# A change to a kernel

A Trainium2 kernel in raw Bass for eight cores. Each change is traced through the code before it is run; then its result is given, and at the end why.

## The inputs

From the reference program:

~~~python
D_MODEL = 1024
BATCH = 8
SEQ = 8192
DEPTH = 1
DEC_BATCH = 32
DEC_SEQ = 2048
PAST_LEN = 128
MIX_WIDTH = D_MODEL
W_A = MIX_WIDTH // 2
W_B = MIX_WIDTH - W_A
HEAD_DIM = 64
N_HEADS_A = W_A // HEAD_DIM
N_HEADS_B = W_B // HEAD_DIM
CONV_A = 3
CONV_B = 31
RMS_EPS = 1e-6
LN_EPS = 1e-5
IN_COLS = 4 * W_A + 3 * W_B
SPLITS = (W_A, 2 * W_A, 3 * W_A, 4 * W_A, 4 * W_A + W_B, 4 * W_A + 2 * W_B)
kernel_name = "hybrid_gated_conv_conformer_encoder"
def setup_inputs(seed: int = 0) -> dict:
    key = jax.random.key(seed)
    ks = jax.random.split(key, 16)
    f32 = jnp.float32
    D = D_MODEL
    x_prompt = jax.random.normal(ks[0], (BATCH, SEQ, D), f32)
    x_sample = jax.random.normal(ks[1], (DEC_BATCH, DEC_SEQ, D), f32)
    c_prompt = jax.random.normal(ks[2], (BATCH, D), f32)
    c_sample = jax.random.normal(ks[3], (DEC_BATCH, D), f32)
    norm_g = 1.0 + 0.02 * jax.random.normal(ks[4], (DEPTH, D), f32)
    w_ada = jax.random.normal(ks[5], (DEPTH, D, 3 * D), f32) * (D ** -0.5)
    b_ada = 0.02 * jax.random.normal(ks[6], (DEPTH, 3 * D), f32)
    w_in = jax.random.normal(ks[7], (DEPTH, D, IN_COLS), f32) * (D ** -0.5)
    conv_a_w = jax.random.normal(ks[8], (DEPTH, CONV_A, W_A), f32) * (CONV_A ** -0.5)
    conv_b_w = jax.random.normal(ks[9], (DEPTH, CONV_B, W_B), f32) * (CONV_B ** -0.5)
    conv_b_b = 0.02 * jax.random.normal(ks[10], (DEPTH, W_B), f32)
    ln_g = 1.0 + 0.02 * jax.random.normal(ks[11], (DEPTH, W_B), f32)
    ln_b = 0.02 * jax.random.normal(ks[12], (DEPTH, W_B), f32)
    w_out = jax.random.normal(ks[13], (DEPTH, MIX_WIDTH, D), f32) * (MIX_WIDTH ** -0.5)
    final_g = 1.0 + 0.02 * jax.random.normal(ks[14], (D,), f32)
    return {"x_prompt": x_prompt, "x_sample": x_sample, "c_prompt": c_prompt, "c_sample": c_sample,
            "norm_g": norm_g, "w_ada": w_ada, "b_ada": b_ada, "w_in": w_in,
            "conv_a_w": conv_a_w, "conv_b_w": conv_b_w, "conv_b_b": conv_b_b,
            "ln_g": ln_g, "ln_b": ln_b, "w_out": w_out, "final_g": final_g}
~~~

## The kernel

This version passes the check below. Parts that the changes do not touch are left out, as marked.

~~~python
import contextlib
import numpy as np
import concourse.bass as bass
import concourse.mybir as mybir
from concourse.bass_utils import run_bass_kernel_spmd
F32 = mybir.dt.float32
BF16 = mybir.dt.bfloat16
AF = mybir.ActivationFunctionType
ALU = mybir.AluOpType
D = 1024
NT = 512
INC = 3584
KB = 31
KA = 3
NQ = 8
UW = NT + 32
XW = NT + 4 * (NQ - 1)
RMS_EPS = 1e-6
LN_EPS = 1e-5
N_CORES = 8
SEQ_TILES = (16, 4, 4, 4, 4)
XBN = 6
N_CONST = 23
def build_nc(seq_tiles=SEQ_TILES):
    nseq = len(seq_tiles)
    n = sum(seq_tiles)
    tile_seq, tile_first, tile_last = [], [], []
    for s, cnt in enumerate(seq_tiles):
        for t in range(cnt):
            tile_seq.append(s)
            tile_first.append(t == 0)
            tile_last.append(t == cnt - 1)
    nc = bass.Bass("TRN2", target_bir_lowering=False)
    x_d = nc.dram_tensor("x", [n * NT, D], F32, kind="ExternalInput").ap()
    cT_d = nc.dram_tensor("cT", [D, nseq], F32, kind="ExternalInput").ap()
    ng_d = nc.dram_tensor("ngT", [128, 8], F32, kind="ExternalInput").ap()
    wada_d = nc.dram_tensor("w_ada", [D, 3 * D], F32, kind="ExternalInput").ap()
    bada_d = nc.dram_tensor("b_ada", [1, 3 * D], F32, kind="ExternalInput").ap()
    badaT_d = nc.dram_tensor("badaT", [128, 16], F32, kind="ExternalInput").ap()
    win_d = nc.dram_tensor("w_in", [D, INC], F32, kind="ExternalInput").ap()
    cbk_d = nc.dram_tensor("cbk", [128, 12], F32, kind="ExternalInput").ap()
    ca_d = nc.dram_tensor("caT", [128, 4 * KA], F32, kind="ExternalInput").ap()
    wsel_d = nc.dram_tensor("wsel", [128, 4 * 4 * NQ], F32, kind="ExternalInput").ap()
    cbb_d = nc.dram_tensor("cbbT", [128, 4], F32, kind="ExternalInput").ap()
    lng_d = nc.dram_tensor("lngT", [128, 4], F32, kind="ExternalInput").ap()
    lnb_d = nc.dram_tensor("lnbT", [128, 4], F32, kind="ExternalInput").ap()
    wout_d = nc.dram_tensor("w_out", [D, D], F32, kind="ExternalInput").ap()
    fg_d = nc.dram_tensor("fg", [1, D], F32, kind="ExternalInput").ap()
    y_d = nc.dram_tensor("y", [n * NT, D], F32, kind="ExternalOutput").ap()
    gate_d = nc.dram_tensor("gate_scratch", [nseq, D], F32).ap()
    with contextlib.ExitStack() as st:
        def sb(name, shape, dt):
            return st.enter_context(nc.sbuf_tensor(name, shape, dt))
        def ps(name, shape, dt):
            return st.enter_context(nc.psum_tensor(name, shape, dt))
        def sem(name):
            return st.enter_context(nc.semaphore(name))
        w_in_sb = sb("w_in_sb", [128, 8, INC], BF16)
        w_out_sb = sb("w_out_sb", [128, 8, D], BF16)
        WC = sb("WC", [128, 4, 4, NQ, 32], BF16)
        Bm = sb("Bm", [128, 128], BF16)
        Bn = sb("Bn", [128, 128], BF16)
        ident = sb("ident", [128, 128], BF16)
        gsT = sb("gsT", [128, 8, nseq], F32)
        shT = sb("shT", [128, 8, nseq], F32)
        fg_bc = sb("fg_bc", [128, D], F32)
        hraw = sb("hraw", [128, 8, NT], BF16)
        xs = [sb("xs%d" % i, [128, D], BF16) for i in range(2)]
        xt = sb("xt", [128, 32, 128], BF16)
        hT = sb("hT", [128, 8, NT], BF16)
        yT = [sb("yT%d" % i, [128, 8, NT], BF16) for i in range(3)]
        u_sb = [sb("u%d" % i, [128, 4, UW], BF16) for i in range(2)]
        X = sb("X", [128, 4, 4, XW], BF16)
        t1_sb = [sb("t1%d" % i, [128, 4, NT + 2], BF16) for i in range(2)]
        sqb = [sb("sq%d" % i, [128, NT], BF16) for i in range(3)]
        xb = [sb("xb%d" % i, [128, D], F32) for i in range(XBN)]
        TA = [sb("TA%d" % i, [128, NT], F32) for i in range(2)]
        TC = sb("TC", [128, NT], F32)
        TR = [sb("TR%d" % i, [128, NT], F32) for i in range(2)]
        vec = sb("vec", [128, 86], F32)
        pb = [ps("pb%d" % i, [128, NT], F32) for i in range(8)]
        CB, RB = pb[0:4], pb[4:8]
        CB0, RB0 = pb[4:8], pb[0:4]
        zq = [t[:] for t in sqb] + [xs[1][:, 0:NT]]
        bgate = sqb[0][:].bitcast(F32)
        scT = sqb[1][:].bitcast(F32).rearrange("p (k s) -> p k s", k=8)
        wsel = sqb[2][:].bitcast(F32)[:, 0:16 * NQ].rearrange("p (j g q) -> p j g q", j=4, g=4)
        t1f = t1_sb[1][:].rearrange("p j n -> p (j n)").bitcast(F32)
        identf, Cm = t1f[:, 0:128], t1f[:, 128:256]
        cT_sb = t1f[:, 256:256 + 8 * nseq].rearrange("p (k s) -> p k s", k=8)
        thc = t1f[:, 320:320 + 8 * nseq].rearrange("p (k s) -> p k s", k=8)
        dg, ngT, cbb = t1f[:, 400:432], t1f[:, 432:440], t1f[:, 456:460]
        badaT = t1f[:, 440:456].rearrange("p (t k) -> p t k", t=2)
        mod_sb, gsb = TC, sqb[2][:].bitcast(F32)
        ones = vec[:, 0:8]
        mhalf = vec[:, 8:12]
        caT = vec[:, 12:24]
        cbk = vec[:, 24:36]
        lng = vec[:, 36:40]
        lnb = vec[:, 40:44]
        cbs = vec[:, 44:48]
        dmy = vec[:, 48:50]
        ssA = vec[:, 50:54]
        msA = vec[:, 54:58]
        rsA = vec[:, 58:62]
        ssE = vec[:, 62:70]
        msE = vec[:, 70:78]
        rsE = vec[:, 78:86]
        wst = [yT[1][:].rearrange("p k n -> p (k n)").bitcast(F32),
               yT[2][:].rearrange("p k n -> p (k n)").bitcast(F32),
               w_out_sb[:, 0:4, :].rearrange("p k n -> p (k n)").bitcast(F32),
               w_out_sb[:, 4:8, :].rearrange("p k n -> p (k n)").bitcast(F32)]
        Xv = X[:].rearrange("p j g n -> p (j g n)").bitcast(F32)
        hv = hraw[:].rearrange("p k n -> p (k n)").bitcast(F32)
        yv = [t[:].rearrange("p k n -> p (k n)").bitcast(F32) for t in yT]
        gate_bc = hv[:, 0:D]
        def stage_of(kc, f):
            slot = (f + 1) % 3
            if kc < 4:
                return Xv[:, kc * D:(kc + 1) * D]
            if kc in (4, 7):
                return hv[:, D:2 * D]
            return yv[slot][:, D:2 * D] if kc == 5 else yv[slot][:, 0:D]
        hTv = hT[:].rearrange("p k n -> p (k n)").bitcast(F32)
        xtv = xt[:].rearrange("p k n -> p (k n)").bitcast(F32)
        x4 = xt[:].rearrange("p k n -> p (k n)").rearrange("p (q n) -> p q n", q=4)
        xblk = xt[:].rearrange("p (k a) n -> p k a n", a=4)
        sq_junk = [t[:].bitcast(BF16) for t in TR]
        s_const, s_cst2 = sem("const_made"), sem("const_late")
        s_th0, s_sct0, s_sct, s_sctz = sem("tanh_c"), sem("silu_c_half"), sem("silu_c"), sem("silu_c_zero")
        s_ld = {k: sem("ld_" + k) for k in ("cT", "ngT", "badaT", "wsel", "cbb", "caT", "cbk", "lng", "lnb", "fg")}
        s_wa = [sem("w_ada%d" % i) for i in range(4)]
        s_ldb = sem("b_gate")
        s_wi = [[sem("w_in%d_%d" % (b, k)) for k in range(4)] for b in range(7)]
        s_mod, s_modc, s_modt, s_gs0, s_gs, s_gt, s_gg, s_gst = (sem("mod_mm"), sem("mod_copy"), sem("mod_tr"), sem("gs_part"), sem("gs_made"),
                                                                sem("gate_mm"), sem("gate_add"), sem("gate_stored"))
        s_cbm, s_cbs, s_cbk, s_wcd, s_wcp = sem("cb_mm"), sem("cbs_made"), sem("cbk_half"), sem("wc_dve"), sem("wc_pool")
        s_xl = [sem("x_loaded%d" % b) for b in range(XBN)]
        s_yst = [sem("y_stored%d" % b) for b in range(XBN)]
        s_xll, s_ysl = [sem("xlast%d" % i) for i in range(4)], [sem("ylast%d" % i) for i in range(4)]
        s_sa, s_ms, s_ra, s_xs = sem("a_square"), sem("a_ms"), sem("a_rs"), sem("xs_made")
        s_xt, s_hr = sem("blocks_turned"), sem("hraw_moved")
        s_tp, s_hT = sem("pe_transposed"), sem("hT_made")
        s_mg, s_mv, s_ma, s_mc, s_mzb, s_mza, s_mb = (sem("mm_g"), sem("mm_v"), sem("mm_a"), sem("mm_c"), sem("mm_zb"), sem("mm_za"), sem("mm_b"))
        s_th, s_ai, s_gb, s_sz = sem("tanh_g"), sem("a_copied"), sem("gb_made"), sem("silu_za")
        s_u, s_uh, s_t1, s_t1h, s_ga = sem("u_made"), sem("u_halo"), sem("t1_made"), sem("t1_halo"), sem("ga_made")
        s_xf, s_cl0, s_cl = sem("X_filled"), sem("conv_tail_part"), sem("conv_tail")
        s_cap, s_ca = sem("conv_a_part"), sem("yA_made")
        s_cv, s_zc, s_ct, s_sq, s_vr, s_ln, s_rs, s_nm, s_so, s_yb = (sem("conv_done"), sem("z_copied"), sem("centred"), sem("squared"), sem("var_done"),
                                                                     sem("ln_var"), sem("rstd"), sem("normed"), sem("silu_z"), sem("yB_made"))
        s_dd, s_ad, s_sf, s_me, s_re, s_fs = sem("out_mm"), sem("res_added"), sem("y_squared"), sem("y_ms"), sem("y_rs"), sem("y_scaled")
        s_gl, s_fl, s_wo = sem("gate_bc"), [sem("wout_stage%d" % k) for k in range(8)], sem("w_out_made")
        order = []
        for i in range(n + 2):
            if i == 0:
                order += [("a", 0, q) for q in range(4)] + [("a", 1, q) for q in range(4) if n > 1]
            elif i < n - 1:
                order += [("a", i + 1, q) for q in range(4)]
            if 2 <= i and i - 2 < n - 1:
                order += [("d", i - 2, q) for q in range(4)]
        slot_of = {k: (m % XBN, m // XBN) for m, k in enumerate(order)}
        stores_before, freed = {}, {}
        for m, (kind, i, q) in enumerate(order):
            b = m % XBN
            if m >= XBN:
                pk, pi, pq = order[m - XBN]
                freed[(kind, i, q)] = (s_xs, 4 * pi + pq + 1) if pk == "a" else (s_yst[b], 16 * (stores_before[(pk, pi, pq)] + 1))
            stores_before[(kind, i, q)] = sum(1 for m2 in range(b, m, XBN) if order[m2][0] == "d")
        folds = {i: tile_seq[i - 1] for i in range(1, n + 1) if tile_first[i - 1]}
        fold_no = {i: k for k, i in enumerate(sorted(folds))}
        mm_blocks = {"g": 5, "v": 4, "a": 0, "c": 2, "zb": 6, "za": 3, "b": 1}
        whole_a = {i - 1 for i in folds} | {n - 2}
        def var_bank(c, j):
            if c == 0:
                return RB[j]
            return RB[((1, 2, 3, 1) if c == n - 1 else (1, 3, 1, 3))[j]]
        def out_bank(d, g):
            if d == n - 1:
                return RB[g % 4]
            return RB[((0, 0, 2, 3, 0, 1, 2, 3) if d == n - 2 else (0, 2, 0, 2, 0, 1, 2, 3))[g]]
        def tensor_program(pe):
            def strips(bank, kc, rhs_of, width, done):
                for g in range(4):
                    m = pe.matmul(bank[32 * g:32 * g + 32, 0:width], lhsT=scT[:, kc, :], rhs=rhs_of(g),
                                  start=(kc == 0), stop=(kc == 7), tile_position=(0, 32 * g))
                m.then_inc(done, 1)
            def transposes(kc, bank, half=0):
                pt = bank[:].bitcast(BF16)[:, half * NT:half * NT + NT]
                for sub in range(4):
                    m = pe.transpose(out=pt[:, sub * 128:(sub + 1) * 128], in_=x4[:, sub, kc * 128:(kc + 1) * 128], identity=ident[:])
                m.then_inc(s_tp, 1)
            def block0(name, banks, done):
                blk = mm_blocks[name]
                for kc in range(8):
                    pe.wait_ge(s_wi[blk][kc // 2], 16)
                    if name == "g":
                        pe.wait_ge(s_hT, kc + 1)
                    for j in range(4):
                        m = pe.matmul(banks[j][:], lhsT=w_in_sb[:, kc, blk * NT + j * 128:blk * NT + j * 128 + 128], rhs=hT[:, kc, :],
                                      start=(kc == 0), stop=(kc == 7))
                        if kc == 7:
                            m.then_inc(done, 1)
            def group(name, i, j, bank, done):
                col = mm_blocks[name] * NT + j * 128
                for kc in range(8):
                    if name == "g" and j == 0:
                        pe.wait_ge(s_hT, 8 * i + kc + 1)
                    m = pe.matmul(bank[:], lhsT=w_in_sb[:, kc, col:col + 128], rhs=hT[:, kc, :], start=(kc == 0), stop=(kc == 7))
                m.then_inc(done, 1)
            def out_group(d, g):
                bank = out_bank(d, g)
                sub, h = g // 2, g % 2
                for kc in range(8):
                    if g == 0 and kc < 4:
                        pe.wait_ge(s_ca, 4 * d + kc + 1)
                    elif g == 0:
                        pe.wait_ge(s_yb, 4 * d + kc - 3)
                    m = pe.matmul(bank[:], lhsT=yT[d % 3][:, kc, sub * 128:(sub + 1) * 128], rhs=w_out_sb[:, kc, h * NT:(h + 1) * NT],
                                  start=(kc == 0), stop=(kc == 7))
                m.then_inc(s_dd, 1)
            def conv(c, j, begun):
                nq = NQ - 1 if begun else NQ
                if begun:
                    pe.wait_ge(s_cl, 4 * c + j + 1)
                else:
                    pe.wait_ge(s_so, 4 * (c - 1) + j + 1)
                for q in range(nq):
                    for g in range(4):
                        m = pe.matmul(CB[j][32 * g:32 * g + 32, :], lhsT=WC[:, j, g, q, :], rhs=X[:, j, g, 4 * q:4 * q + NT],
                                      start=(q == 0 and not begun), stop=(q == nq - 1), tile_position=(0, 32 * g), skip_group_check=begun)
                m.then_inc(s_cv, 1)
            def centre(c, j):
                pe.wait_ge(s_zc, 4 * c + j + 1)
                pe.matmul(CB[j][:], lhsT=Bn[:], rhs=zq[j], start=False, stop=True, skip_group_check=True).then_inc(s_ct, 1)
            def var(c, j):
                bank = var_bank(c, j)
                pe.wait_ge(s_sq, 4 * c + j + 1)
                pe.matmul(bank[:], lhsT=Bm[:], rhs=zq[j], start=True, stop=True).then_inc(s_vr, 1)
# ... lines 239 to 390 left out
            def a_square(i, q):
                b, k = slot_of[("a", i, q)]
                act.wait_ge(s_xl[b], 16 * (k + 1))
                if i >= 1:
                    act.wait_ge(s_ms, i)
                if i >= 3:
                    act.wait_ge(s_yb, 4 * (i - 3) + 3 + q % 2)
                if q >= 2:
                    act.wait_ge(s_sa, 4 * i + q - 1)
                elif i >= 1:
                    act.wait_ge(s_sa, 4 * i)
                act.activation(out=sq_junk[q % 2], in_=xb[b][:], func=AF.Square, accum_out=ssA[:, q:q + 1]).then_inc(s_sa, 1)
            def ln_out(c, j):
                act.wait_ge(s_nm, 4 * c + (3, 4, 3, 4)[j])
                if c == 0 and j == 0:
                    act.wait_ge(s_ld["lng"], 16)
                    act.wait_ge(s_ld["lnb"], 16)
                if j >= 2:
                    act.wait_ge(s_yb, 4 * c + j - 1)
                act.activation(out=TR[j % 2][:], in_=CB[j][:], func=AF.Silu, scale=lng[:, j:j + 1], bias=lnb[:, j:j + 1]).then_inc(s_so, 1)
            def fin_square(d, q):
                act.wait_ge(s_ad, 8 * d + 2 * q + 2)
                if d == n - 1:
                    src = (hTv, xtv)[q // 2][:, (q % 2) * D:(q % 2 + 1) * D]
                else:
                    src = xb[slot_of[("d", d, q)][0]][:]
                act.wait_ge(s_xt, 4 * (min(d + 3, n - 1) - 1))
                if 4 * d + q >= 1:
                    act.wait_ge(s_sf, 4 * d + q)
                e = (4 * d + q) % 8
                act.activation(out=xs[0][:], in_=src, func=AF.Square, accum_out=ssE[:, e:e + 1]).then_inc(s_sf, 1)
# ... lines 422 to 434 left out
            def square(c, j):
                act.wait_ge(s_ct, 4 * c + j + 1)
                act.activation(out=zq[j], in_=CB[j][:], func=AF.Square, bias=cbs[:, j:j + 1], scale=1.0).then_inc(s_sq, 1)
            def rstd(c, j):
                act.wait_ge(s_vr, 4 * c + j + 1)
                if j >= 2:
                    act.wait_ge(s_nm, 4 * c + j - 1)
                elif c >= 1:
                    act.wait_ge(s_yb, 4 * (c - 1) + j + 3)
                if j < 2:
                    act.wait_ge(s_sa, 4 * min(c + 3, n))
                vbank = var_bank(c, j)
                act.activation(out=TR[j % 2][:], in_=vbank[:], func=AF.Ln, bias=LN_EPS, scale=1.0).then_inc(s_ln, 1)
                act.wait_ge(s_ln, 4 * c + j + 1)
                act.activation(out=TR[j % 2][:], in_=TR[j % 2][:], func=AF.Exp, scale=-0.5).then_inc(s_rs, 1)
            def pre_table(func, col):
                act.activation(out=dmy[:, col:col + 1], in_=ones[:, 0:1], func=func)
# ... lines 452 to 521 left out
            def ms_a(i):
                dve.wait_ge(s_sa, 4 * i + 4)
                if i >= 1:
                    dve.wait_ge(s_ra, i)
                dve.tensor_scalar(out=msA, in0=ssA, scalar1=1.0 / D, scalar2=RMS_EPS, op0=ALU.mult, op1=ALU.add).then_inc(s_ms, 1)
            def halo(i, bufs, w, made, done):
                cur_, prv = bufs[i % 2], bufs[1 - i % 2]
                dve.wait_ge(made, 4 * i + 4)
                if tile_first[i]:
                    m = dve.memset(cur_[:, :, 0:w], 0.0)
                else:
                    dve.tensor_copy(out=prv[:, :, NT + w:NT + 2 * w], in_=cur_[:, :, w:2 * w])
                    m = dve.tensor_copy(out=cur_[:, :, 0:w], in_=prv[:, :, NT:NT + w])
                if tile_last[i]:
                    m = dve.memset(cur_[:, :, NT + w:NT + 2 * w], 0.0)
                m.then_inc(done, 1)
# ... lines 538 to 569 left out
            def norm(c, j):
                dve.wait_ge(s_rs, 4 * c + j + 1)
                dve.scalar_tensor_tensor(out=CB[j][:], in0=CB[j][:], scalar=cbs[:, j:j + 1], in1=TR[j % 2][:],
                                         op0=ALU.add, op1=ALU.mult).then_inc(s_nm, 1)
            def rows(d, q):
                if d == n - 1:
                    return (hTv, xtv)[q // 2][:, (q % 2) * D:(q % 2 + 1) * D]
                return xb[slot_of[("d", d, q)][0]][:]
            def add(d, g):
                q, h = g // 2, g % 2
                bank = out_bank(d, g)
                dve.wait_ge(s_dd, 8 * d + g + 1)
                if h == 0 and d == n - 1:
                    dve.wait_ge(s_xll[q], 16)
                elif h == 0:
                    b, k = slot_of[("d", d, q)]
                    dve.wait_ge(s_xl[b], 16 * (k + 1))
                r = rows(d, q)[:, h * NT:(h + 1) * NT]
                dve.tensor_tensor(out=r, in0=bank[:], in1=r, op=ALU.add).then_inc(s_ad, 1)
            def fin_ms(d, q):
                e = (4 * d + q) % 8
                dve.wait_ge(s_sf, 4 * d + q + 1)
                dve.tensor_scalar(out=msE[:, e:e + 1], in0=ssE[:, e:e + 1], scalar1=1.0 / D, scalar2=RMS_EPS, op0=ALU.mult, op1=ALU.add).then_inc(s_me, 1)
            def fin_scale(d, q):
                e = (4 * d + q) % 8
                dve.wait_ge(s_re, 4 * d + q + 1)
                if d == 0 and q == 0:
                    dve.wait_ge(s_ld["fg"], 16)
                r = rows(d, q)
                dve.scalar_tensor_tensor(out=r, in0=r, scalar=rsE[:, e:e + 1], in1=fg_bc[:], op0=ALU.mult, op1=ALU.mult).then_inc(s_fs, 1)
            def modulate(i):
                s = tile_seq[i]
                dve.wait_ge(s_mb, 4 * i)
                dve.wait_ge(s_hr, 256 * (i - 1))
                for kc in range(8):
                    dve.tensor_scalar(out=hT[:, kc, :].rearrange("p (t r s) -> p t r s", t=4, r=4),
                                      in0=hraw[:, kc, :].rearrange("p (r t s) -> p t r s", r=4, t=4), scalar1=gsT[:, kc, s:s + 1], scalar2=shT[:, kc, s:s + 1],
                                      op0=ALU.mult, op1=ALU.add).then_inc(s_hT, 1)
            def turn_blocks(i, q):
                if q == 0 and i == 2:
                    dve.wait_ge(s_tp, 16)
                elif q == 0:
                    dve.wait_ge(s_hr, 256 * (i - 2))
                dve.wait_ge(s_xs, 4 * i + q + 1)
                dve.transpose(out=xt[:, :, 32 * q:32 * q + 32], in_=xs[q % 2][:]).then_inc(s_xt, 1)
            def modulate_bank(i, kc, bank, half=0):
                s = tile_seq[i]
                dve.wait_ge(s_tp, kc + 1 if i == 0 else 8 * i + 2 * (kc // 2) + 2)
                dve.tensor_scalar(out=hT[:, kc, :], in0=bank[:].bitcast(BF16)[:, half * NT:half * NT + NT], scalar1=gsT[:, kc, s:s + 1], scalar2=shT[:, kc, s:s + 1],
                                  op0=ALU.mult, op1=ALU.add).then_inc(s_hT, 1)
# ... lines 620 to 750 left out
                        norm(c, 2)
                        norm(c, 3)
                        add(d, 2)
                        conv_a(c, 3)
                        add(d, 3)
                        add(d, 4)
                        add(d, 5)
                        fin_ms(d, 0)
                        add(d, 6)
                        fin_ms(d, 1)
                        fin_scale(d, 0)
                        add(d, 7)
                        fin_scale(d, 1)
                        fin_ms(d, 2)
                elif c >= n:
                    for g in range(8):
                        add(d, g)
                        if g in (3, 5, 7):
                            fin_ms(d, (g - 3) // 2)
                        elif g in (4, 6):
                            fin_scale(d, (g - 4) // 2)
                    fin_scale(d, 2)
                    fin_ms(d, 3)
                    fin_scale(d, 3)
        def gpsimd_program(pool):
            made = [0]
            def const(op):
                made[0] += 1
                op.then_inc(s_const, 1)
            def again():
                pool.wait_ge(s_const, made[0])
            def mk_ident(t):
                const(pool.memset(t, 0.0))
                again()
                const(pool.affine_select(out=t, in_=t, compare_op=ALU.not_equal, fill=1.0, base=0, pattern=[[-1, 128]], channel_multiplier=1))
            def mk_block(t, val, diag=None):
                const(pool.memset(t, val))
                again()
                const(pool.affine_select(out=t[:, 0:64], in_=t[:, 0:64], compare_op=ALU.is_ge, fill=0.0, base=63,
                                         pattern=[[0, 64]], channel_multiplier=-1))
                const(pool.affine_select(out=t[:, 64:128], in_=t[:, 64:128], compare_op=ALU.is_ge, fill=0.0, base=-64,
                                         pattern=[[0, 64]], channel_multiplier=1))
                if diag is not None:
                    again()
                    const(pool.affine_select(out=t, in_=t, compare_op=ALU.not_equal, fill=diag, base=0, pattern=[[-1, 128]], channel_multiplier=1))
            def load_w_in(blk):
                for k2 in range(4):
                    pool.dma_start(out=w_in_sb[:, 2 * k2:2 * k2 + 2, blk * NT:(blk + 1) * NT],
                                   in_=win_d[k2 * 256:(k2 + 1) * 256, blk * NT:(blk + 1) * NT].rearrange("(k p) n -> p k n", p=128)).then_inc(s_wi[blk][k2], 16)
            def rs_a(i):
                pool.wait_ge(s_ms, i + 1)
                if i >= 1:
                    pool.wait_ge(s_xs, 4 * i)
                pool.tensor_tensor(out=rsA, in0=msA, in1=mhalf, op=ALU.pow).then_inc(s_ra, 1)
                pool.wait_ge(s_ra, i + 1)
                if i == 1:
                    pool.wait_ge(s_tp, 8)
                elif i >= 4:
                    pool.wait_ge(s_sf, 4 * (i - 3))
                for q in range(4):
                    b, k = slot_of[("a", i, q)]
                    if i >= 2 and 4 * (i - 2) + q >= 2:
                        pool.wait_ge(s_xt, 4 * (i - 2) + q - 1)
                    if i >= 3 and q == 1:
                        pool.wait_ge(s_vr, 4 * (i - 2))
                    if q == 2 and i - 2 in folds:
                        product(i - 2, 7)
                    pool.tensor_scalar(out=x4[:, q, :] if i < 2 else xs[q % 2][:], in0=xb[b][:], scalar1=rsA[:, q:q + 1], scalar2=1.0, op0=ALU.mult, op1=ALU.mult).then_inc(s_xs, 1)
            def y_b(c, j):
                pool.wait_ge(s_so, 4 * c + j + 1)
                pool.wait_ge(s_gb, 4 * c + j + 1)
                pool.tensor_tensor(out=yT[c % 3][:, 4 + j, :], in0=TR[j % 2][:], in1=yT[c % 3][:, 4 + j, :], op=ALU.mult).then_inc(s_yb, 1)
            def fin_rs(d, q):
                e = (4 * d + q) % 8
                pool.wait_ge(s_me, 4 * d + q + 1)
                pool.tensor_tensor(out=rsE[:, e:e + 1], in0=msE[:, e:e + 1], in1=mhalf[:, 0:1], op=ALU.pow).then_inc(s_re, 1)
            def product(i, kc):
                pool.wait_ge(s_fl[kc], 16 * (fold_no[i] + 1))
                pool.tensor_tensor(out=w_out_sb[:, kc, :], in0=stage_of(kc, i), in1=gate_bc, op=ALU.mult).then_inc(s_wo, 1)
            pool.memset(scT, 0.0).then_inc(s_sctz, 1)
            mk_ident(ident[:])
            mk_ident(identf)
            mk_block(Cm, -1.0 / 64, diag=63.0 / 64)
            mk_block(Bm[:], 1.0 / 64)
            mk_block(Bn[:], -1.0 / 64)
            const(pool.memset(dg, 0.0))
            for k4 in range(4):
                again()
                const(pool.affine_select(out=dg, in_=dg, compare_op=ALU.not_equal, fill=0.5, base=-32 * k4, pattern=[[-1, 32]], channel_multiplier=1))
            for t in u_sb:
                const(pool.memset(t[:], 0.0))
            const(pool.memset(ones, 1.0))
            const(pool.memset(mhalf, -0.5))
            again()
            pool.wait_ge(s_wa[1], 32)
            load_w_in(5)
            rs_a(0)
            for blk in (4, 0, 2, 6, 3, 1):
                load_w_in(blk)
            for i in range(n + 2):
                cur, c, d = i < n, i - 1, i - 2
                if i - 1 in folds:
                    pool.wait_ge(s_gl, 16 * (fold_no[i - 1] + 1))
                    if d - 1 >= 0:
                        pool.wait_ge(s_dd, 8 * d)
                    product(i - 1, 4)
                for j in range(4):
                    if 2 <= i <= n:
                        y_b(i - 2, j)
                    if j == 1 and d >= 1:
                        fin_rs(d - 1, 3)
                    if i - 1 in folds:
                        product(i - 1, j)
                if i - 1 in folds:
                    product(i - 1, 5)
                    product(i - 1, 6)
                if i == 0:
                    pool.wait_ge(s_ld["wsel"], 16)
                    for j in (1, 3):
                        pool.tensor_tensor(out=WC[:, j].rearrange("p g q c -> p (g q) c"),
                                           in0=wsel[:, j].rearrange("p g q -> p (g q)").unsqueeze(2).to_broadcast([128, 4 * NQ, 32]),
                                           in1=dg.unsqueeze(1).to_broadcast([128, 4 * NQ, 32]), op=ALU.mult).then_inc(s_wcp, 1)
                if i + 1 < n:
                    rs_a(i + 1)
                elif i - 1 in folds:
                    product(i - 1, 7)
                if i == n:
                    for j in range(4):
                        y_b(c, j)
                if d >= 0:
                    fin_rs(d, 0)
                    fin_rs(d, 1)
                    fin_rs(d, 2)
                if c >= n:
                    fin_rs(d, 3)
        def sync_program(sp):
            def small(t, dram, key):
                sp.dma_start(out=t, in_=dram).then_inc(s_ld[key], 16)
            def x_load(kind, i, q):
                b, k = slot_of[(kind, i, q)]
                if (kind, i, q) in freed:
                    sp.wait_ge(*freed[(kind, i, q)])
                r = i * NT + q * 128
                sp.dma_start(out=xb[b][:], in_=x_d[r:r + 128, :]).then_inc(s_xl[b], 16)
            def x_fill(c):
                sp.wait_ge(s_uh, min(c + 2, n))
                if c >= 1:
                    sp.wait_ge(s_cv, 4 * c)
                if c in folds:
                    sp.wait_ge(s_wo, 8 * fold_no[c] + 5)
                u = u_sb[c % 2]
                for g in range(4):
                    for k4 in range(4):
                        sp.dma_start(out=X[32 * k4:32 * k4 + 32, :, g, :], in_=u[32 * g:32 * g + 32, :, k4:k4 + XW]).then_inc(s_xf, 16)
            def move_blocks(i):
                if i - 2 in folds:
                    sp.wait_ge(s_wo, 8 * (fold_no[i - 2] + 1))
                if i >= 3:
                    sp.wait_ge(s_hT, 8 * i)
                sp.wait_ge(s_xt, 4 * (i - 1))
                for r in range(4):
                    for a in range(4):
                        sp.dma_start(out=hraw[32 * a:32 * a + 32, :, 128 * r:128 * r + 128], in_=xblk[32 * r:32 * r + 32, :, a, :]).then_inc(s_hr, 16)
            def y_store(d, q):
                sp.wait_ge(s_fs, 4 * d + q + 1)
                r = d * NT + q * 128
                if d == n - 1:
                    sp.dma_start(out=y_d[r:r + 128, :], in_=(hTv, xtv)[q // 2][:, (q % 2) * D:(q % 2 + 1) * D]).then_inc(s_ysl[q], 16)
                else:
                    b, k = slot_of[("d", d, q)]
                    sp.dma_start(out=y_d[r:r + 128, :], in_=xb[b][:]).then_inc(s_yst[b], 16)
            def w_ada_load(m):
                if m >= 4:
                    sp.wait_ge(s_mod, min(m - 3, 8))
                buf = wst[m % 4]
                if m < 8:
                    sp.dma_start(out=buf, in_=wada_d[m * 128:(m + 1) * 128, 0:2 * D]).then_inc(s_wa[m % 4], 16)
                else:
                    sp.dma_start(out=buf.rearrange("p (k n) -> p k n", k=2),
                                 in_=wada_d[(m - 8) * 256:(m - 7) * 256, 2 * D:3 * D].rearrange("(k p) n -> p k n", p=128)).then_inc(s_wa[m % 4], 16)
            def fold_load(i, kc):
                sp.dma_start(out=stage_of(kc, i), in_=wout_d[kc * 128:(kc + 1) * 128, :]).then_inc(s_fl[kc], 16)
            small(cT_sb, cT_d.rearrange("(k p) s -> p k s", p=128), "cT")
            for m in range(4):
                w_ada_load(m)
            for q in range(4):
                x_load("a", 0, q)
            small(ngT, ng_d, "ngT")
            small(badaT, badaT_d.rearrange("p (t k) -> p t k", t=2), "badaT")
            small(wsel, wsel_d.rearrange("p (j g q) -> p j g q", j=4, g=4), "wsel")
            small(cbb, cbb_d, "cbb")
            small(caT, ca_d, "caT")
            small(cbk, cbk_d, "cbk")
            small(lng, lng_d, "lng")
            small(lnb, lnb_d, "lnb")
            for m in range(4, 8):
                w_ada_load(m)
            for i in range(n + 2):
                cur, c, d = i < n, i - 1, i - 2
                if 1 <= i < n - 1:
                    for q in range(4):
                        x_load("a", i + 1, q)
                if i - 1 in folds:
                    if d - 1 >= 0:
                        sp.wait_ge(s_dd, 8 * d)
                    fold_load(i - 1, 5)
                    fold_load(i - 1, 6)
                    sp.wait_ge(s_wo, 8 * fold_no[i - 1] + 1)
                    fold_load(i - 1, 7)
                if d >= 1:
                    y_store(d - 1, 2)
                    y_store(d - 1, 3)
                if 1 <= i < n:
                    x_fill(i - 1)
                if i == 0:
                    sp.wait_ge(s_wi[2][3], 16)
                    for q in range(4):
                        x_load("a", 1, q)
                    small(fg_bc[:], fg_d.partition_broadcast(128), "fg")
                    sp.wait_ge(s_wi[3][3], 16)
                    for g in range(4):
                        sp.dma_start(out=bgate[32 * g:32 * g + nseq, :],
                                     in_=bada_d[0:1, 2 * D + 256 * g:2 * D + 256 * (g + 1)].partition_broadcast(nseq)).then_inc(s_ldb, 16)
                    for m in range(8, 12):
                        w_ada_load(m)
                if i == 1:
                    sp.wait_ge(s_gg, 4)
                    for g in range(4):
                        sp.dma_start(out=gate_d[:, 256 * g:256 * (g + 1)], in_=gsb[32 * g:32 * g + nseq, 0:256]).then_inc(s_gst, 16)
                if d >= 0 and d < n - 1:
                    for q in range(4):
                        x_load("d", d, q)
                if 1 <= i < n - 1:
                    move_blocks(i + 1)
                if i == n:
                    sp.wait_ge(s_mb, 4 * n)
                    sp.wait_ge(s_hr, 256 * (n - 2))
                    for q in range(4):
                        sp.dma_start(out=(hTv, xtv)[q // 2][:, (q % 2) * D:(q % 2 + 1) * D],
                                     in_=x_d[(n - 1) * NT + q * 128:(n - 1) * NT + (q + 1) * 128, :]).then_inc(s_xll[q], 16)
                if i in folds:
                    if i == 1:
                        sp.wait_ge(s_gst, 64)
                    if i + 1 < n:
                        sp.wait_ge(s_hT, 8 * (i + 2))
                    sp.dma_start(out=gate_bc, in_=gate_d[folds[i]:folds[i] + 1, :].partition_broadcast(128)).then_inc(s_gl, 16)
                    sp.wait_ge(s_cv, 4 * i)
                    for kc in range(5):
                        fold_load(i, kc)
                if i == n - 1:
                    x_fill(i)
                if d >= 0:
                    y_store(d, 0)
                    y_store(d, 1)
            y_store(n - 1, 2)
            y_store(n - 1, 3)
            for b in range(XBN):
                cnt = sum(1 for m, k in enumerate(order) if k[0] == "d" and m % XBN == b)
                if cnt:
                    sp.wait_ge(s_yst[b], 16 * cnt)
            for q in range(4):
                sp.wait_ge(s_ysl[q], 16)
        with nc.Block() as block:
            @block.tensor
            def _(e):
                tensor_program(e)
            @block.scalar
            def _(e):
                scalar_program(e)
            @block.vector
            def _(e):
                vector_program(e)
            @block.gpsimd
            def _(e):
                gpsimd_program(e)
            @block.sync
            def _(e):
                sync_program(e)
    return nc
def _core_inputs(k, x_prompt, x_sample, c_prompt, c_sample, shared):
    xs4 = x_sample[4 * k:4 * k + 4].reshape(-1, D)
    x = np.concatenate([x_prompt[k], xs4], axis=0)
    cT = np.ascontiguousarray(np.concatenate([c_prompt[k][None], c_sample[4 * k:4 * k + 4]], axis=0).T)
    m = {"x": np.ascontiguousarray(x, dtype=np.float32), "cT": cT.astype(np.float32)}
    m.update(shared)
    return m
def _wsel(w):
    out = np.zeros((4, 32, 4, 4, NQ), np.float32)
    wk = w.reshape(KB, 4, 4, 32)
    for q in range(NQ):
        for k4 in range(4):
            if 4 * q + k4 < KB:
                out[k4, :, :, :, q] = wk[4 * q + k4].transpose(2, 0, 1)
    return np.ascontiguousarray(out.reshape(128, 4 * 4 * NQ))
def _shared(norm_g, w_ada, b_ada, w_in, conv_a_w, conv_b_w, conv_b_b, ln_g, ln_b, w_out, final_g):
    f = lambda a: np.ascontiguousarray(np.asarray(a, dtype=np.float32))
    return {
        "ngT": f(np.asarray(norm_g)[0].reshape(8, 128).T),
        "w_ada": f(np.asarray(w_ada)[0]),
        "b_ada": f(np.asarray(b_ada)[0].reshape(1, 3 * D)),
        "badaT": f(np.asarray(b_ada)[0][:2 * D].reshape(16, 128).T),
        "w_in": f(np.asarray(w_in)[0]),
        "caT": f(np.asarray(conv_a_w)[0].reshape(KA, 4, 128).transpose(2, 1, 0).reshape(128, 4 * KA)),
        "wsel": _wsel(np.asarray(conv_b_w, dtype=np.float32)[0]),
        "cbk": f(np.asarray(conv_b_w)[0][28:31].reshape(3, 4, 128).transpose(2, 1, 0).reshape(128, 12)),
        "cbbT": f(np.asarray(conv_b_b)[0].reshape(4, 128).T),
        "lngT": f(np.asarray(ln_g)[0].reshape(4, 128).T),
        "lnbT": f(np.asarray(ln_b)[0].reshape(4, 128).T),
        "w_out": f(np.asarray(w_out)[0]),
        "fg": f(np.asarray(final_g).reshape(1, D)),
    }
def kernel(x_prompt, x_sample, c_prompt, c_sample, norm_g, w_ada, b_ada, w_in,
           conv_a_w, conv_b_w, conv_b_b, ln_g, ln_b, w_out, final_g):
    x_prompt = np.asarray(x_prompt, dtype=np.float32)
    x_sample = np.asarray(x_sample, dtype=np.float32)
    c_prompt = np.asarray(c_prompt, dtype=np.float32)
    c_sample = np.asarray(c_sample, dtype=np.float32)
    shared = _shared(norm_g, w_ada, b_ada, w_in, conv_a_w, conv_b_w, conv_b_b, ln_g, ln_b, w_out, final_g)
    nc = build_nc(SEQ_TILES)
    in_maps = [_core_inputs(k, x_prompt, x_sample, c_prompt, c_sample, shared) for k in range(N_CORES)]
    res = run_bass_kernel_spmd(nc, in_maps, core_ids=list(range(N_CORES)))
    y_prompt = np.empty_like(x_prompt)
    y_sample = np.empty_like(x_sample)
    for k in range(N_CORES):
        y = res.results[k]["y"]
        y_prompt[k] = y[:8192]
        y_sample[4 * k:4 * k + 4] = y[8192:].reshape(4, 2048, D)
    return (y_prompt, y_sample)
~~~

## The check

Each version is built for the chip and then run in the instruction-level simulator with its race detector on. The run must end, and the outputs must be finite and agree with the reference within bounds. A version can fail by a data race, a semaphore race, a deadlock, NaN or inf, wrong values, a read of memory that it has not written, or a refusal by the build. The simulator fills memory that was never written with NaN and refuses most reads of bytes that still belong to an earlier tile. The race detector takes semaphore waits and drains, with what follows from them, as order. Queue order serves between TensorE's matmuls and transposes, except in the row-tile case below; on another engine it does not order a compute instruction's write after an earlier compute instruction's read, whatever the distance. It also counts as data races, when nothing orders them, two engines on one PSUM bank and 32-partition quadrant, reads included; two matmuls from different row tiles of one tiling mode into one bank and quadrant; and two Pool instructions in which different Q7 cores both read or both write the same 16 partitions, the cores being counted from each operand's start partition. A wait on an engine's compute instruction covers its earlier compute instructions. Most reads of SBUF or PSUM bytes last written under another tensor's name are refused, padding included.

## Change 1, to the kernel above

~~~diff
--- before.py
+++ after.py
@@ -19,7 +19,7 @@
 LN_EPS = 1e-5
 N_CORES = 8
 SEQ_TILES = (16, 4, 4, 4, 4)
-XBN = 6
+XBN = 5
 N_CONST = 23
 def build_nc(seq_tiles=SEQ_TILES):
     nseq = len(seq_tiles)
~~~

### Trace

1. The diff has one hunk: `XBN = 6` becomes `XBN = 5`. It touches the list `xb` (five tiles of [128, 1024] F32 instead of six), the lists `s_xl` and `s_yst` (five semaphores each), `slot_of` (`m % XBN`, `m // XBN`), `freed`, `stores_before`, and the closing wait loop. No shape, PSUM bank or other buffer changes.

2. Space and indices. SBUF use falls by 4 KiB per partition. All printed uses of `xb`, `s_xl` and `s_yst` index with the slot from `slot_of`, which is 0 to 4. No new operand appears, so legality closes at once. Some lines are left out, and nothing is assumed about them.

3. The load order, with n = 32. At i=0, `order` gets a0 (m 0 to 3) and a1 (m 4 to 7); at i=1, a2 (8 to 11); at i=2, a3 (12 to 15) and then d0 (16 to 19); at i=3, a4 (20 to 23) and then d1 (24 to 27); each middle trip adds eight more. Each load with m >= 5 waits for the consumer of entry m-5.

4. First trips: can the early waits be met? a1 q1..q3 (m 5 to 7) wait `s_xs` 1, 2, 3, from `rs_a(0)`, which Pool issues before its loop and which needs only the a0 loads already issued. a2 (m 8 to 11) waits `s_xs` 4 to 7; the last is a1 q2, in `rs_a(1)`, at the end of Pool's trip 0. a3 (m 12 to 15) waits `s_xs` 8 to 11. Trip 1's `move_blocks(2)` waits `s_xt` 4, and each `turn_blocks(2, q)` follows `s_xs` 4*2+q+1, so `s_xs` is already 12. These three groups close.

5. d0 (m 16 to 19) follows m 11 to 14, that is a2 q3 and a3 q0..q2: `s_xs` 12 to 15. The passing version asked for 11 to 14. Value 15 needs `rs_a(3)` at q=2, which waits `s_xt` 5, that is `turn_blocks(3, 0)`. Could Vector have placed that after an `add(0, g)` that needs d0 q3? Vector's order there is left out, so this remains open; a stall there would be of the same kind as any other.

6. Trip i=3: a4 (m 20 to 23) follows m 15 to 18: a3 q3, d0 q0, d0 q1, d0 q2. The first asks `s_xs` 16, which trip 2's `move_blocks(3)` has covered through `s_xt` 8. The other three take the `s_yst` branch of `freed`. For q=3, m=23 gives slot 3; earlier slot-3 entries m 3, 8 and 13 are all "a", so `stores_before` is 0 and the wait is `s_yst[3]` >= 16.

7. Who issues that increment? Only `y_store(0, 2)`. The sync loop at trip 2 (d=0) ends with `y_store(d, 0)` and `y_store(d, 1)`, which serve a4 q1 and q2. `y_store(d - 1, 2)` runs at trip 3 under `if d >= 1`, and stands after `x_load("a", i + 1, q)` in the same trip. The same sync instruction stream therefore reaches `sp.wait_ge(s_yst[3], 16)` before it can issue the only DMA that would raise it.

8. Could another increment meet it? `s_yst[3]` is raised only by `y_store` of "d" entries in slot 3; later ones are issued after this point on the same stream. The value remains 0. Each engine has its own instruction stream, as the Trainium skill's architecture page states, so no other engine can issue the store for sync.

9. Check against six slots: a4 q2 and q3 (m 22, 23) would follow m 16 and 17, which are d0 q0 and q1, both stored at the end of trip 2. The sixth slot was exactly what kept the late stores of q2 and q3 out of the next tile's wait. With five, every middle trip would have the same inversion; trip 3 meets it first.

10. Does data go wrong before then? Reuse of a slot still waits for `s_xs` of its reader, and Pool's scaling waits `s_ms`, which follows all four squares through `s_sa`. d slots wait for the full 16 of their store. No unordered access to `xb` is introduced in the printed lines. The closing loop's counts follow `order` with the new modulus and would match, if it were reached.

11. Weighing: the self-wait at `x_load("a", 4, 3)` is certain on every schedule, since sync waits on its own later store. The unresolved point in step 5 could only stall earlier. No race or wrong value is found ahead of it, so a hang is the forecast.

Verdict before the run: it deadlocks (chance of passing: 2 in 100).

### Result

The version deadlocked.

~~~text
DeadlockException: Deadlock detected!
simulate(): machine quiescent with 5 timeline(s) still parked — deadlock:
  Core 0: SP waits for an instruction of its own.
  Core 0: SP is stuck at I-26811 (EventSemaphore, just before kernel.py:894): y_stored3 (Sem170) is 0 and must be >= 16. SP I-26814 (DMACopy, kernel.py:921) would add 16, but comes 3 instructions after this wait, on the same engine; 23 more instructions would add to it.
  Core 0: PE is stuck at I-1527 (EventSemaphore, just before kernel.py:208): a_copied (Sem196) is 14 and must be >= 15. ACT I-15853 (Activation, kernel.py:478) would add 1, but comes 7 instructions after I-15846, where ACT is stuck; 113 more instructions would add to it.
  Core 0: ACT is stuck at I-15846 (EventSemaphore, just after kernel.py:402): x_loaded3 (Sem165) is 64 and must be >= 80. SP I-26812 (DMACopy, kernel.py:894) would add 16, but comes 1 instruction after I-26811, where SP is stuck; 45 more instructions would add to it.
  Core 0: PL is stuck at I-25566 (EventSemaphore, just before kernel.py:804): a_ms (Sem181) is 4 and must be >= 5. DVE I-20263 (TensorScalarPtr, kernel.py:526) would add 1, but comes 4 instructions after I-20259, where DVE is stuck; 27 more instructions would add to it.
  Core 0: DVE is stuck at I-20259 (EventSemaphore, just before kernel.py:688): a_copied (Sem196) is 14 and must be >= 15. ACT I-15853 (Activation, kernel.py:478) would add 1, but comes 7 instructions after I-15846, where ACT is stuck; 113 more instructions would add to it.
~~~

## Trying a fix

Steps 6 and 7 found it: SP's own line shows y_stored3 at 0 against 16 before `x_load("a", 4, 3)`, while the increment comes from `y_store(0, 2)`, 3 instructions later on SP. ACT's x_loaded3, at 64 against 80, is that unissued load. A repair must issue that store first.

~~~diff
--- before.py
+++ after.py
@@ -950,4 +950,6 @@
                 if 1 <= i < n - 1:
                     for q in range(4):
+                        if q == 3 and d >= 1:
+                            y_store(d - 1, 2)
                         x_load("a", i + 1, q)
                 if i - 1 in folds:
@@ -959,5 +961,6 @@
                     fold_load(i - 1, 7)
                 if d >= 1:
-                    y_store(d - 1, 2)
+                    if i >= n - 1:
+                        y_store(d - 1, 2)
                     y_store(d - 1, 3)
                 if 1 <= i < n:
~~~

Each middle trip now issues the q2 store before the load that reuses its slot; the last trips keep their place, so the counts hold. The risk is that `fin_scale(d - 1, 2)` stands behind work that needs this load. Pool, parked in `rs_a(4)`, had already passed `fin_rs(0, 3)` and hence `fin_ms(0, 3)`, which likely follows that scaling. Waits for d rows repeat trip 2's pattern, which the run completed. A pass is likely. Chance of passing: 88 in 100.

The patched version passed the check.

The pass confirms the cure and that Vector's left-out order, which the forecast guessed at with "likely", allows it; it was not run on a chip. Two claims need trimming: "Waits for d rows repeat trip 2's pattern" fails for q0, since d0 q0 follows a2 q3 and d1 q0 follows the store of d0 q3; and in trips 31 and 32 q1 to q3 follow stored d rows. No order beyond what five slots need is added. Among what five slots themselves give up, against six, is that a q3 row's load may be issued while the older q2 row still holds its buffer.

## Why change 1 failed

The deciding rule comes from code and message: an instruction behind a blocked wait on the same stream cannot satisfy it. In the passing kernel six slots paired a4 q2 and q3 with d0 q0 and q1, whose stores end trip 2. A chip would hang likewise (not run): the Trainium skill's DMA page puts semaphore waits on the issuing sequencer, before dispatch.

The trace in hindsight. The forecast of a deadlock was right, by the real cause; steps 6 and 7 decided it.

Step 4 is false where `rs_a(0)` "needs only the a0 loads already issued": it also waits `s_ms`, and Pool first passes `pool.wait_ge(s_wa[1], 32)`, which takes w_ada loads 1 and 5, the latter behind an `s_mod` wait. Its conclusion holds, since SP got past those loads.

The doubt of step 5 rested on Vector's left-out order. The failing run settles it: SP had issued entries 19 to 22 before stopping at 23. Step 2 is loose: `freed` and the closing loop index `s_yst` by `m % XBN` and `range(XBN)`, not through `slot_of`, though these too give 0 to 4. Step 9 goes too far on q3: with five slots d0 q3 (entry 19) is followed by d1 q0 (entry 24), which is loaded after `y_store(0, 3)`, so only the store of q2 was in the wrong place. Step 10 could not be tested past the stop by the failing run; the patched version ran to its end, with no race and the outputs within bounds.

To carry over. When a ring of load buffers is made smaller, recompute which earlier entry each load now follows, and check that the store or reader freeing that slot is issued before the load wherever both are on one engine's stream, and, on one stream or on different ones, that nothing leading to it waits for that load or for work issued behind it.
